# mLSTM head loop: reload of the output-gate tile, count of the transposed-result copies, and PE filler work around the result transpose

A Trainium2 kernel in raw Bass, reviewed for correctness before it was run.

## The reference

~~~python
import jax, jax.numpy as jnp
from jax import lax
import numpy as np
D_MODEL = 1024
BATCH = 1
SEQ = 1024
DEPTH = 1
N_MEM = 256
ML_HEADS = 4
ML_DIM = 1024
ML_HEAD_DIM = ML_DIM // ML_HEADS
ML_CHUNK = 128
HG_EXPAND = 128
HG_DIM = 1024
HG_HEADS = HG_DIM // HG_EXPAND
HG_VDIM = HG_DIM // HG_HEADS
HG_CHUNK = 64
X_HEADS = 4
X_HEAD_DIM = D_MODEL // X_HEADS
D_FF = 2816
CONV_W = 3
EPS = 1e-6
IN_SPLITS = (2 * ML_DIM, ML_DIM, ML_DIM, 4 * ML_HEADS,
             HG_DIM, HG_DIM, HG_DIM, HG_DIM, HG_DIM,
             D_MODEL, D_MODEL)
IN_DIM = 4 * ML_DIM + 4 * ML_HEADS + 5 * HG_DIM + 2 * D_MODEL
kernel_name = "hybrid_mlstm_hgrn2_gated_merge_encoder"
def rmsnorm(x, g):
    xf = x.astype(jnp.float32)
    y = xf * lax.rsqrt(jnp.mean(xf * xf, axis=-1, keepdims=True) + EPS)
    return (y * g.astype(jnp.float32)).astype(x.dtype)
def dwconv(x, w, b):
    c = x.shape[-1]
    k = w.shape[0]
    y = lax.conv_general_dilated(x, w[:, None, :].astype(x.dtype), window_strides=(1,),
                                 padding=[(k // 2, k // 2)],
                                 dimension_numbers=('NWC', 'WIO', 'NWC'),
                                 feature_group_count=c)
    return y + b.astype(x.dtype)
def to_heads(t, h):
    b, s, c = t.shape
    return t.reshape(b, s, h, c // h).transpose(0, 2, 1, 3)
def head_rmsnorm(t, g):
    b, h, s, d = t.shape
    t = t.transpose(0, 2, 1, 3)
    y = t * lax.rsqrt(jnp.mean(t * t, axis=-1, keepdims=True) + EPS)
    return y.reshape(b, s, h * d) * g.astype(jnp.float32)
def split_cols(t, sizes):
    out, o = [], 0
    for n in sizes:
        out.append(t[..., o:o + n])
        o += n
    return out
def to_chunks(t, l):
    nc = t.shape[2] // l
    return jnp.moveaxis(t.reshape(t.shape[:2] + (nc, l) + t.shape[3:]), 2, 0)
def from_chunks(t):
    t = jnp.moveaxis(t, 0, 2)
    return t.reshape(t.shape[:2] + (t.shape[2] * t.shape[3],) + t.shape[4:])
def mlstm_scan(q, k, v, log_i, log_f):
    b_, h_, s_, d = q.shape
    l = ML_CHUNK
    causal = jnp.tril(jnp.ones((l, l), dtype=bool))
    def step(carry, inp):
        c_st, n_st, m_st = carry
        qc, kc, vc, ic, fc = inp
        bcum = jnp.cumsum(fc, axis=-1)
        log_d = jnp.where(causal, bcum[..., :, None] - bcum[..., None, :] + ic[..., None, :], -jnp.inf)
        m_inter = bcum + m_st[..., None]
        m_t = jnp.maximum(m_inter, jnp.max(log_d, axis=-1))
        dmat = jnp.exp(log_d - m_t[..., None])
        sc = jnp.einsum('bhtd,bhsd->bhts', qc, kc) * dmat
        w_inter = jnp.exp(m_inter - m_t)
        num = jnp.einsum('bhts,bhsv->bhtv', sc, vc) + w_inter[..., None] * jnp.einsum('bhtk,bhkv->bhtv', qc, c_st)
        den = jnp.sum(sc, axis=-1) + w_inter * jnp.einsum('bhtk,bhk->bht', qc, n_st)
        hc = num / jnp.maximum(jnp.abs(den), jnp.exp(-m_t))[..., None]
        g_end = bcum[..., -1]
        log_w = g_end[..., None] - bcum + ic
        m_new = jnp.maximum(g_end + m_st, jnp.max(log_w, axis=-1))
        wgt = jnp.exp(log_w - m_new[..., None])
        decay = jnp.exp(g_end + m_st - m_new)
        c_new = decay[..., None, None] * c_st + jnp.einsum('bhs,bhsk,bhsv->bhkv', wgt, kc, vc)
        n_new = decay[..., None] * n_st + jnp.einsum('bhs,bhsk->bhk', wgt, kc)
        return (c_new, n_new, m_new), hc
    init = (jnp.zeros((b_, h_, d, d), jnp.float32), jnp.zeros((b_, h_, d), jnp.float32),
            jnp.zeros((b_, h_), jnp.float32))
    xs = (to_chunks(q, l), to_chunks(k, l), to_chunks(v, l), to_chunks(log_i, l), to_chunks(log_f, l))
    _, hs = lax.scan(step, init, xs)
    return from_chunks(hs)
def hgrn2_scan(q, k, v, log_f):
    b_, h_, s_, dk = q.shape
    dv = v.shape[-1]
    l = HG_CHUNK
    causal = jnp.tril(jnp.ones((l, l), dtype=bool))[:, :, None]
    def step(s_st, inp):
        qc, kc, vc, fc = inp
        bcum = jnp.cumsum(fc, axis=-2)
        rel = bcum[:, :, :, None, :] - bcum[:, :, None, :, :]
        dec = jnp.exp(jnp.where(causal, rel, -jnp.inf))
        att = jnp.einsum('bhtk,bhtsk,bhsk->bhts', qc, dec, kc)
        oc = jnp.einsum('bhts,bhsv->bhtv', att, vc) + jnp.einsum('bhtk,bhkv->bhtv', qc * jnp.exp(bcum), s_st)
        b_end = bcum[:, :, -1]
        kd = kc * jnp.exp(b_end[:, :, None] - bcum)
        s_new = jnp.exp(b_end)[..., None] * s_st + jnp.einsum('bhsk,bhsv->bhkv', kd, vc)
        return s_new, oc
    init = jnp.zeros((b_, h_, dk, dv), jnp.float32)
    xs = (to_chunks(q, l), to_chunks(k, l), to_chunks(v, l), to_chunks(log_f, l))
    _, os_ = lax.scan(step, init, xs)
    return from_chunks(os_)
def flip(t):
    return jnp.flip(t, axis=2)
def setup_inputs(seed: int = 0) -> dict:
    key = jax.random.key(seed)
    ks = jax.random.split(key, 26)
    f32 = jnp.float32
    def nrm(k, shape, scale):
        return jax.random.normal(k, shape, f32) * scale
    def gain(k, shape):
        return 1.0 + 0.02 * jax.random.normal(k, shape, f32)
    fbias_mask = jnp.array([0.0, 1.0, 0.0, 1.0], f32)[:, None]
    ml_gate_b = (fbias_mask * jnp.linspace(3.0, 6.0, ML_HEADS, dtype=f32)[None, :])[None] \
        + nrm(ks[6], (DEPTH, 4, ML_HEADS), 0.1)
    return {
        "x": nrm(ks[0], (BATCH, SEQ, D_MODEL), 1.0),
        "mem": nrm(ks[1], (BATCH, N_MEM, D_MODEL), 1.0),
        "norm_mix_g": gain(ks[2], (DEPTH, D_MODEL)),
        "w_in": nrm(ks[3], (DEPTH, D_MODEL, IN_DIM), D_MODEL ** -0.5),
        "ml_conv_w": nrm(ks[4], (DEPTH, CONV_W, 2 * ML_DIM), CONV_W ** -0.5),
        "ml_conv_b": nrm(ks[5], (DEPTH, 2 * ML_DIM), 0.02),
        "ml_gate_b": ml_gate_b,
        "ml_norm_g": gain(ks[7], (DEPTH, ML_DIM)),
        "hg_lb": nrm(ks[8], (2, DEPTH + 1, HG_DIM), 0.1),
        "hg_norm_g": gain(ks[9], (DEPTH, HG_DIM)),
        "w_branch_m": nrm(ks[10], (DEPTH, ML_DIM, D_MODEL), ML_DIM ** -0.5),
        "w_branch_h": nrm(ks[11], (DEPTH, HG_DIM, D_MODEL), HG_DIM ** -0.5),
        "w_out": nrm(ks[12], (DEPTH, D_MODEL, D_MODEL), D_MODEL ** -0.5),
        "norm_x_g": gain(ks[13], (DEPTH, D_MODEL)),
        "norm_mem_g": gain(ks[14], (DEPTH, D_MODEL)),
        "w_q_x": nrm(ks[15], (DEPTH, D_MODEL, D_MODEL), D_MODEL ** -0.5),
        "w_kv_x": nrm(ks[16], (DEPTH, D_MODEL, 2 * D_MODEL), D_MODEL ** -0.5),
        "w_o_x": nrm(ks[17], (DEPTH, D_MODEL, D_MODEL), D_MODEL ** -0.5),
        "norm_ffn_g": gain(ks[18], (DEPTH, D_MODEL)),
        "w_up": nrm(ks[19], (DEPTH, D_MODEL, 2 * D_FF), D_MODEL ** -0.5),
        "ffn_conv_w": nrm(ks[20], (DEPTH, CONV_W, D_FF), CONV_W ** -0.5),
        "ffn_conv_b": nrm(ks[21], (DEPTH, D_FF), 0.02),
        "w_down": nrm(ks[22], (DEPTH, D_FF, D_MODEL), D_FF ** -0.5),
        "norm_final_g": gain(ks[23], (D_MODEL,)),
    }
def reference(x, mem, norm_mix_g, w_in, ml_conv_w, ml_conv_b, ml_gate_b, ml_norm_g, hg_lb,
              hg_norm_g, w_branch_m, w_branch_h, w_out, norm_x_g, norm_mem_g, w_q_x, w_kv_x,
              w_o_x, norm_ffn_g, w_up, ffn_conv_w, ffn_conv_b, w_down, norm_final_g):
    f32 = jnp.float32
    dt = x.dtype
    bsz, seq, _ = x.shape
    lb_all = jnp.cumsum(jax.nn.softmax(hg_lb.astype(f32), axis=1), axis=1)
    for l in range(DEPTH):
        z = rmsnorm(x, norm_mix_g[l])
        proj = z @ w_in[l]
        (ml_qk, ml_v, ml_o, ml_g, hg_q, hg_ff, hg_fb, hg_i, hg_g,
         gate_m, gate_h) = split_cols(proj, IN_SPLITS)
        qk = jax.nn.silu(dwconv(ml_qk, ml_conv_w[l], ml_conv_b[l]))
        q_m = to_heads(qk[..., :ML_DIM], ML_HEADS).astype(f32)
        k_m = to_heads(qk[..., ML_DIM:], ML_HEADS).astype(f32) * (ML_HEAD_DIM ** -0.5)
        v_m = to_heads(ml_v, ML_HEADS).astype(f32)
        gates = (ml_g.reshape(bsz, seq, 4, ML_HEADS) + ml_gate_b[l].astype(dt)).astype(f32)
        gates = gates.transpose(2, 0, 3, 1)
        h_fwd = mlstm_scan(q_m, k_m, v_m, gates[0], jax.nn.log_sigmoid(gates[1]))
        h_bwd = flip(mlstm_scan(flip(q_m), flip(k_m), flip(v_m), flip(gates[2]),
                                flip(jax.nn.log_sigmoid(gates[3]))))
        y_m = (head_rmsnorm(h_fwd + h_bwd, ml_norm_g[l]) * jax.nn.sigmoid(ml_o.astype(f32))).astype(dt)
        lb = lb_all[:, l].reshape(2, HG_HEADS, 1, HG_EXPAND)
        q_h = to_heads(jax.nn.silu(hg_q), HG_HEADS).astype(f32)
        v_h = to_heads(hg_i, HG_HEADS).astype(f32)
        f_fwd = lb[0] + (1.0 - lb[0]) * jax.nn.sigmoid(to_heads(hg_ff, HG_HEADS).astype(f32))
        f_bwd = lb[1] + (1.0 - lb[1]) * jax.nn.sigmoid(to_heads(hg_fb, HG_HEADS).astype(f32))
        o_fwd = hgrn2_scan(q_h, 1.0 - f_fwd, v_h, jnp.log(f_fwd))
        o_bwd = flip(hgrn2_scan(flip(q_h), flip(1.0 - f_bwd), flip(v_h), flip(jnp.log(f_bwd))))
        y_h = (head_rmsnorm(o_fwd + o_bwd, hg_norm_g[l]) * jax.nn.silu(hg_g.astype(f32))).astype(dt)
        merged = jax.nn.sigmoid(gate_m) * (y_m @ w_branch_m[l]) + jax.nn.sigmoid(gate_h) * (y_h @ w_branch_h[l])
        x = x + merged @ w_out[l]
        u = rmsnorm(x, norm_x_g[l])
        mn = rmsnorm(mem, norm_mem_g[l])
        q_x = (u @ w_q_x[l]).reshape(bsz, seq, X_HEADS, X_HEAD_DIM)
        kv = (mn @ w_kv_x[l]).reshape(bsz, N_MEM, 2, X_HEADS, X_HEAD_DIM)
        scores = jnp.einsum('bshd,bmhd->bhsm', q_x.astype(f32), kv[:, :, 0].astype(f32)) * (X_HEAD_DIM ** -0.5)
        probs = jax.nn.softmax(scores, axis=-1).astype(dt)
        att = jnp.einsum('bhsm,bmhd->bshd', probs, kv[:, :, 1]).reshape(bsz, seq, D_MODEL)
        x = x + att @ w_o_x[l]
        u = rmsnorm(x, norm_ffn_g[l])
        up = u @ w_up[l]
        a = dwconv(up[..., :D_FF], ffn_conv_w[l], ffn_conv_b[l])
        x = x + (jax.nn.gelu(a) * up[..., D_FF:]) @ w_down[l]
    return rmsnorm(x, norm_final_g)
_drawn_inputs = setup_inputs
def setup_inputs(seed=0):
    import zlib
    import numpy as np
    out = dict(_drawn_inputs(seed))
    spreads = {}
    factors = {'norm_mix_g': 3.933,
     'ml_conv_b': 64.0,
     'ml_norm_g': 21.671,
     'hg_lb': 8.0,
     'hg_norm_g': 8.0,
     'norm_x_g': 8.0,
     'norm_mem_g': 8.0,
     'norm_ffn_g': 14.424,
     'ffn_conv_b': 19.316,
     'norm_final_g': 8.441}
    for name, (base, spread) in spreads.items():
        noise = np.random.default_rng([zlib.crc32(name.encode()), seed]).standard_normal(out[name].shape)
        drawn = base * np.exp(spread * noise) if base else spread * noise
        out[name] = __import__('jax').numpy.asarray(drawn.astype(out[name].dtype))
    for name, factor in factors.items():
        out[name] = (out[name] * factor).astype(out[name].dtype)
    return out
~~~

## The kernel before

This version passed the check below.

Parts that the change does not touch are left out, as marked.

~~~python
from contextlib import ExitStack
import concourse.bass as bass
from concourse import mybir
ALU = mybir.AluOpType
ACT = mybir.ActivationFunctionType
F32 = mybir.dt.float32
F32R = mybir.dt.float32r
U8 = mybir.dt.uint8
AX_X = mybir.AxisListType.X
P = 128
D = 1024
T = 1024
M = 256
KT = D // P
NT = T // P
HALF = T // 2
BC = 256
FF = 2816
EPS = 1e-6
ML_HEADS, HG_HEADS, X_HEADS = 4, 8, 4
XN = 6
LEVELS = 7
ROWS = 36
BWD = 32
GATE_COL = 4096
HG_T_COL, HG_N_COL, MERGE_COL = 4112, 7184, 9232
# ... lines 27 to 40 left out
KV = 8
FIRST_UNITS = KV + 2
B_HGT = KV + 1
B_HGN = B_HGT + 12
B_ML = B_HGN + 8
B_GATE = B_ML + 16
B_BRANCH = B_GATE + 8
B_OUT = B_BRANCH + 8
B_Q = B_OUT + 4
B_O = B_Q + 4
B_FF = B_O + 4
NFF = FF // BC
FF_TURNS = (NFF - 3) // 2
# ... lines 54 to 68 left out
class Line:
    def __init__(self, eng, sem):
        self.eng, self.sem, self.n = eng, sem, 0
    def __call__(self, ins):
        self.n += 1
        ins.then_inc(self.sem, 1)
        self.eng.wait_ge(self.sem, self.n)
    def free(self, ins):
        self.n += 1
        ins.then_inc(self.sem, 1)
# ... lines 79 to 99 left out
def build(nc, A, out):
# ... lines 101 to 104 left out
    with ExitStack() as ctx:
        def sb(name, shape, dt=F32, c=ctx):
            return c.enter_context(nc.sbuf_tensor(name, shape, dt))
        def sem(name):
            return ctx.enter_context(nc.semaphore(name))
        def dram(name, shape):
            return nc.dram_tensor(name, shape, F32, kind="Internal").ap()
# ... lines 112 to 179 left out
        with ExitStack() as c:
# ... lines 181 to 183 left out
            Y = sb("Y", [P, 2, T], F32, c)
            tot = sb("tot", [P, 2 * (T - NT)], F32, c)
            X = sb("X", [P, 2, T], F32, c)
# ... lines 187 to 193 left out
        with ExitStack() as c:
# ... lines 195 to 206 left out
            C = sb("C", [P, 2, 2, BC + 1], F32, c)
# ... lines 208 to 218 left out
        with ExitStack() as c:
            acc = sb("acc", [P, NT, D], F32, c)
            with ExitStack() as c1:
                kx = sb("kx", [P, 8, M], F32, c1)
                vx = sb("vx", [P, 2, D], F32, c1)
                with ExitStack() as c2:
                    PT = sb("PT", [P, 2, T], F32, c2)
# ... lines 226 to 237 left out
        ps = ctx.enter_context(nc.psum_tensor("ps", [P, 8, 512], F32))
# ... lines 239 to 262 left out
        m_w_ld = [sem("m_w_ld%d" % k) for k in range(2)]
        m_og, m_y, m_yt, m_ytc, m_st, op_hi, op_lo, gt_ld0 = [
            sem(n) for n in ("m_og", "m_y", "m_yt", "m_ytc", "m_st", "op_hi", "op_lo", "gt_ld0")]
        gt_ld1, gt_sig, br_done, br_st0, br_st1, kx_ld, a_sc, a_mx = [
            sem(n) for n in ("gt_ld1", "gt_sig", "br_done", "br_st0", "br_st1", "kx_ld", "a_sc", "a_mx")]
# ... lines 268 to 362 left out
        def _(pool):
# ... lines 364 to 464 left out
                    pool.wait_ge(h_yt, HG_HEADS)
                    for k in range(2):
                        load_rows(wrow, 1, 0, k, m_w_ld[k])
            load_q(0)
            pool.wait_ge(st[0], 16 * 21)
            pool.wait_ge(st[1], 16 * 20)
            load_v(0)
            hg_pool(0, False)
            with pool.Fori(1, HG_HEADS - 1) as h:
                hg_pool(h, False)
            hg_pool(HG_HEADS - 1, True)
            pool.wait_ge(conv_st, 256)
            pool.wait_ge(h_y, HG_HEADS)
            pool.wait_ge(h_st, 128)
            pool.wait_ge(st[0], 16 * 29)
            pool.wait_ge(st[1], 16 * 28)
            def ml_pool(j, first, last=False):
                line.restart()
                pool.wait_ge(m_kn, j + 1)
                pool.wait_ge(m_sel, j + 1)
                for s in range(NT):
                    jump = NT - 1 - 2 * s
                    if s:
                        if s == 1:
                            pool.wait_ge(m_q_ld, j * 16 + 16)
                        if s in (1, NT // 2):
                            pool.wait_ge(m_w_ld[s // 4], j * 32 + 32)
                        if s >= 3:
                            pool.wait_ge(m_in, j * NT + s - 1)
                        pool.tensor_tensor(view(qw, s % 2 * 4 * P, [2 * P, 2], [P, 2], [1, P]),
                                           view(mq, s * P, [jump * P, 2], [T, 2], [1, P]),
                                           view(wrow, s * P, [T + jump * P, 2], [0, 2], [1, P]), ALU.mult).then_inc(m_qw, 1)
                    if s < NT - 1:
                        if s >= 2:
                            pool.wait_ge(m_ub, j * (NT - 1) + s - 1)
                        pool.tensor_tensor(kw[:, s % 2], view(kN, s * BC, [jump * BC, 2], [1, BC]),
                                           view(hcol, 2 * NT + 2 * s, [2 * jump + 1, 2], [0, BC]), ALU.mult).then_inc(m_kw, 1)
                    if s == 0:
                        if not first:
                            pool.wait_ge(m_st, j * 16)
                        pool.dma_start(mo[:], mN[:, ml_cols(j, 1)].rearrange("(c p) n -> p c n", p=P)).then_inc(m_o_ld, 16)
                        if not last:
                            pool.wait_ge(m_sc, j + 1)
                            load_mk(j + 1)
                        else:
                            pool.wait_ge(m_sc, ML_HEADS)
                            pool.wait_ge(h_st, 128)
                            pool.dma_start(mk[:], yT_d[D:D + BC, :].rearrange("(k p) t -> p k t", p=P)).then_inc(y_ld, 16)
                    if s == NT // 2 and not last:
                        pool.wait_ge(m_in, j * NT + NT // 2)
                        load_rows(Em, 0, j + 1, 0, m_e_ld[0])
                        pool.wait_ge(m_qw, j * (NT - 1) + NT // 2 - 1)
                        load_rows(wrow, 1, j + 1, 0, m_w_ld[0])
                if not last:
                    pool.wait_ge(m_qw, j * (NT - 1) + NT - 1)
                    load_mq(j + 1)
                    load_rows(wrow, 1, j + 1, 1, m_w_ld[1])
                    pool.wait_ge(m_in, j * NT + NT)
                    load_rows(Em, 0, j + 1, 1, m_e_ld[1])
                    load_mv(j + 1)
                pool.wait_ge(m_ss, j + 1)
                line(pool.tensor_tensor(rstd[:, 1], ss[:, 1], per_ml[:].to_broadcast([P, 8]), ALU.mult))
                line(pool.tensor_tensor(rstd[:, 1], rstd[:, 1], eps_col[:].to_broadcast([P, 8]), ALU.add))
                signal(pool, pool.tensor_tensor(rstd[:, 1], rstd[:, 1], negh[:].to_broadcast([P, 8]), ALU.pow), m_rs, j + 1)
            ml_pool(0, True)
            with pool.Fori(1, ML_HEADS - 1) as j:
                ml_pool(j, False)
            ml_pool(ML_HEADS - 1, False, True)
            def operand_loads(dst, src, tiles, loaded):
                for k in tiles:
                    pool.dma_start(dst[:, k], src[k * P:(k + 1) * P, :]).then_inc(loaded[k], 16)
            def gate_loads(q):
                j, kind, c = q // 4, 1 - q // 2 % 2, q % 2
                r = kind * D + j * BC + c * P
                pool.dma_start(gt[:, q % 2], mgT[r:r + P, :]).then_inc(gt_ld[q % 2], 16)
# ... lines 540 to 580 left out
        def _(act):
# ... lines 582 to 626 left out
            for w in range(2, len(NORM0)):
# ... lines 628 to 635 left out
                if w == 2:
                    act.wait_ge(col_tr, 1)
                    line.free(act.activation(colT[:, 0:112], ps[:, 3, 0:112], ACT.Copy))
                    signal(act, act.activation(colT[:, 112:200], ps[:, 3, P:P + 88], ACT.Copy), col_ready, 1)
            split_hi(Blk(KV + 1))
# ... lines 641 to 678 left out
            for b in range(2):
                ins = act.activation(qc[:, 12 * b:12 * b + 12],
                                     view(ps, (4 + b) * 512, [ROWS, 12], [BWD, 2], [1, 4]), ACT.Copy)
                line.free(ins)
            line(act.activation(decb[:].rearrange("p c d h -> p (c d h)"), ps[:, 6, 0:64], ACT.Copy))
            act.sem_inc(grow_act, 2)
# ... lines 685 to 790 left out
            def ml_act(j, step, last=False):
# ... lines 792 to 805 left out
                def squares(s):
                    act.wait_ge(m_hm, j * NT + s + 1)
                    for d, c in ((0, s), (1, NT - 1 - s)):
# ... lines 809 to 811 left out
                        elif d:
                            line(ins)
                        else:
                            line.free(ins)
                for s in range(NT - 1):
                    if s == 1:
                        split_hi(b[1])
                    if s == 5:
                        split_hi(b[1].ahead(1))
                    if s > NT // 2:
                        squares(s - 1)
                    if s < 6:
                        gate_unit(s)
                    if s == 3:
                        act.wait_ge(m_o_ld, j * 16 + 16)
                        signal(act, act.activation(mo[:], mo[:], ACT.Sigmoid), m_og, j + 1)
                    if s == NT // 2 and not last:
                        decay_exp(j + 1, 0)
                if last:
                    act.wait_ge(y_ld, 16)
                    act.wait_ge(m_kw, ML_HEADS * (NT - 1))
                    signal(act, act.activation(y_hi[:], mk[:], ACT.Copy), y_cut, 1)
                squares(NT - 2)
                squares(NT - 1)
                gate_unit(6)
                if not last:
                    token_keys(j + 1)
                    decay_exp(j + 1, 1)
                else:
                    gate_unit(7)
                    for p in range(2):
                        operand_hi(p, a_hi, a_raw, p + 2)
                act.wait_ge(m_yt, j + 1)
                staged = mo[:].rearrange("p c n -> p (c n)").rearrange("p (k t) -> p k t", k=2)
                for k in range(2):
                    o = (4 + 2 * k if last else 2 + 4 * k) * 512
                    ins = act.activation(staged[:, k], psw[:, o:o + D], ACT.Copy, scale=gcol[:, k:k + 1])
                    if k:
                        signal(act, ins, m_ytc, j + 1)
                    else:
                        line.free(ins)
                act.dma_start(yT_d[at(rowy, BC), :].rearrange("(k p) t -> p k t", p=P), staged).then_inc(m_st, 16)
                if not last:
                    gate_unit(7)
            token_keys(0)
            ml_act(0, 0)
            with act.Fori(1, ML_HEADS - 1) as j:
                ml_act(j, 2)
            ml_act(ML_HEADS - 1, 2, True)
            for p in range(2, KT):
                operand_hi(p, a_hi, a_raw, (p + 2) % KT)
            q = 0
            for n in range(8):
                split_hi(Blk(B_BRANCH + n + 1))
                if n == 0:
                    for k in range(KT):
                        operand_hi(KT + k, b_hi, b_raw)
                        if k == 1:
                            for u in range(4):
                                if u % 2 == 0:
                                    act.wait_ge(st[u // 2], 16 * (37 - u // 2))
                                unit_out(Blk(B_BRANCH), u)
                if n == 7:
                    for k in range(KT - 2):
                        operand_hi(2 * KT + k, a_hi, a_raw)
                for c in range(2):
                    act.wait_ge(gt_ld[q % 2], 16 * (q // 2 + 1))
                    signal(act, act.activation(gt[:, q % 2], gt[:, q % 2], ACT.Sigmoid), gt_sig, q + 1)
                    if n:
                        act.wait_ge(br_done, q - 1)
                        unit_out(Blk(B_BRANCH + n), 2 * c)
                        unit_out(Blk(B_BRANCH + n), 2 * c + 1)
                    if n % 2:
                        act.wait_ge(br_done, q + 1)
                    if n == 7:
                        signal(act, act.activation(a_hi[:, KT - 2 + c], mg[:, c], ACT.Copy), op_hi, 3 * KT - 1 + c)
                    elif n % 2:
                        r = (n // 2) * BC + c * P
# ... lines 890 to 993 left out
        def _(dve):
# ... lines 995 to 1035 left out
            for k in range(4):
                split_lo(Blk(B_HGT + k + 1))
                if k == 0:
                    dve.wait_ge(grow_ld, 64)
                    for d in range(2):
                        r = slice(BWD * d, BWD * d + 4)
                        line.free(dve.tensor_scalar(gi[r], gi[r], gate_bias[r, 0:1], None, ALU.add))
                        line(dve.tensor_scalar(gf[r], gf[r], gate_bias[r, 1:2], None, ALU.add))
                    signal(dve, dve.scalar_tensor_tensor(gw[:, 0], gf[:], -1.0, gf[:], ALU.mult, ALU.min), grow_dve, 1)
                if k == 1:
                    dve.wait_ge(grow_act, 1)
                    line(dve.scalar_tensor_tensor(gf[:], gf[:], 0.0, gw[:, 1], ALU.min, ALU.subtract))
                    F_, B_ = slice(0, 4), slice(BWD, BWD + 4)
                    line.free(dve.tensor_tensor_scan(gm[F_], gf[F_], gi[F_], 0.0, ALU.add, ALU.max))
                    line.free(dve.tensor_tensor_scan(gm[B_, ::-1], gf[B_, ::-1], gi[B_, ::-1], 0.0, ALU.add, ALU.max))
                    line.free(dve.tensor_tensor_scan(gbc[F_], greset[F_], gf[F_], 0.0, ALU.mult, ALU.add))
                    line(dve.tensor_tensor_scan(gbc[B_, ::-1], greset[B_, ::-1], gf[B_, ::-1], 0.0, ALU.mult, ALU.add))
                    line(dve.tensor_tensor(gi[:], gi[:], gbc[:], ALU.subtract))
                    line(dve.tensor_tensor(gbc[:], gbc[:], gm[:], ALU.subtract))
                    line.free(dve.tensor_copy(gms[F_, 1:NT], gm[F_, P - 1:T - P:P]))
                    line.free(dve.tensor_copy(gms[B_, 0:NT - 1], gm[B_, P::P]))
                    line.free(dve.tensor_copy(gre[F_], gbc[F_, P - 1::P]))
                    line(dve.tensor_copy(gre[B_], gbc[B_, 0::P]))
                    c3 = lambda a: a.rearrange("p (c t) -> p c t", c=NT)
                    bc = lambda a: a[:].rearrange("p (c o) -> p c o", o=1).to_broadcast([ROWS, NT, P])
                    line.free(dve.tensor_tensor(c3(gw[:, 0]), c3(gbc[:]), bc(gms), ALU.add))
                    line.free(dve.tensor_tensor(c3(gw[:, 2]), c3(gi[:]), bc(gre), ALU.add))
                    line.free(dve.tensor_scalar(gw[:, 1], gm[:], -1.0, None, ALU.mult))
                    signal(dve, dve.tensor_tensor(gdec[:], gre[:], gms[:], ALU.add), grow_dve, 2)
                if k == 2:
# ... lines 1066 to 1082 left out
            def hg_start(h):
                line.free(dve.tensor_copy(lb_h[:, 0], lb[:, :, at(h, 1)].rearrange("p d o -> p (d o)")))
                line(dve.tensor_copy(lb_h[:, 1], lb_rest[:, :, at(h, 1)].rearrange("p d o -> p (d o)")))
                dve.wait_ge(h_sgate, h + 1)
# ... lines 1087 to 1099 left out
            def head_cols(j):
                line.free(dve.tensor_copy(hcol[:], cols[:, 0:2, :, :, at(j, 1)].rearrange("p q c d o -> p q c (d o)")))
                signal(dve, dve.tensor_copy(hdec[:], decb[:, :, :, at(j, 1)].rearrange("p c d o -> p c (d o)")), m_sel, j + 1)
            def input_cols(j):
# ... lines 1104 to 1110 left out
            def hg_dve(h, step, last=False):
# ... lines 1112 to 1117 left out
                if step:
                    dve.wait_ge(h_ytc, h)
                line.free(dve.tensor_copy(gcol[:, 0:1], hg_g[:, at(h, 1)]))
                f2 = dve.snap(h * 2) if step else 0
                line.free(dve.tensor_copy(cw[:, :, 0:3].rearrange("p c w -> p w c"), mcw[:, :, at(f2, 2)]))
                line(dve.tensor_copy(cw[:, :, 3:4].rearrange("p c w -> p (c w)"), mcb[:, at(f2, 2)]))
                split_lo(bN)
# ... lines 1125 to 1160 left out
                U = lambda d, c: psw[:, 2048 + d * D + c * P:2048 + d * D + (c + 1) * P]
# ... lines 1162 to 1165 left out
                for k in range(1, NT - 1):
                    line.free(dve.scalar_tensor_tensor(Sall[:, 0, k + 1], Sall[:, 0, k], tot[:, o + NT + k:o + NT + k + 1], U(0, k), ALU.mult, ALU.add))
                    c = NT - 1 - k
                    ins = dve.scalar_tensor_tensor(Sall[:, 1, c - 1], Sall[:, 1, c], tot[:, o + c:o + c + 1], U(1, c), ALU.mult, ALU.add)
# ... lines 1170 to 1184 left out
                for c in range(NT):
                    ins = dve.scalar_tensor_tensor(qs[:, c * P:(c + 1) * P], psw[:, 2048 + c * P:2048 + (c + 1) * P], rstd[:, 1, c:c + 1],
                                                   gv[:, c], ALU.mult, ALU.mult)
                    if c < NT - 1:
                        line.free(ins)
                    else:
                        signal(dve, ins, h_y, h + 1)
# ... lines 1192 to 1207 left out
            def ml_dve(j, step, last=False):
                line.restart()
                b = [Blk(B_GATE, j, step), Blk(B_GATE + 1, j, step)]
                for h in range(2):
                    decayed_scores(j, h)
                if not step:
                    dve.wait_ge(h_st, 128)
                for s in range(NT):
                    g = j * NT + s
                    cf, cb = s, NT - 1 - s
                    step_c = 2 * (cb - cf) + 1
                    dve.wait_ge(m_in, g + 1)
                    raw_den = view(ps, 2 * 512 + BC, [512, 2])
                    line(dve.tensor_tensor(den[:, 0], raw_den, view(hcol, 2 * cf, [step_c, 2]), ALU.max))
                    line(dve.scalar_tensor_tensor(den[:, 0], raw_den, -1.0, den[:, 0], ALU.mult, ALU.max))
                    line(dve.reciprocal(den[:, 1], den[:, 0]))
                    for d, c in ((0, cf), (1, cb)):
                        if s < NT // 2:
                            ins = dve.tensor_scalar(Hm[:, c], ps[:, 2 + d, 0:BC], den[:, 1, d:d + 1], None, ALU.mult)
                        else:
                            ins = dve.scalar_tensor_tensor(Hm[:, c], ps[:, 2 + d, 0:BC], den[:, 1, d:d + 1], Hm[:, c], ALU.mult, ALU.add)
                        if d:
                            signal(dve, ins, m_hm, g + 1)
                        else:
                            line.free(ins)
                    if s < NT - 1:
                        for d, c, done in ((0, cf, m_uf), (1, cb, m_ub)):
                            dve.wait_ge(done, j * (NT - 1) + s + 1)
                            u = ps[:, 4 + 2 * d:6 + 2 * d, 0:BC + 1]
                            if s:
                                ins = dve.scalar_tensor_tensor(C[:, d], C[:, d], hdec[:, c, d:d + 1], u, ALU.mult, ALU.add)
                            else:
                                ins = dve.tensor_copy(C[:, d], u)
                            if d:
                                signal(dve, ins, m_c, j * (NT - 1) + s + 1)
                            else:
                                line.free(ins)
                    if s == 1:
                        split_lo(b[1])
                        if step:
                            dve.wait_ge(m_ytc, j)
                        f2 = dve.snap(j * 2) if step else 0
                        line(dve.tensor_copy(gcol[:], ml_g[:, at(f2, 2)]))
                    if s == NT // 2 and not last:
                        input_cols(j + 1)
                        decay_args(j + 1, 0)
                    if s == 5:
                        split_lo(b[1].ahead(1))
                if not last:
                    head_cols(j + 1)
                    decay_args(j + 1, 1)
                else:
                    dve.wait_ge(y_cut, 1)
                    signal(dve, dve.tensor_tensor(y_lo[:], mk[:], y_hi[:], ALU.subtract), y_sub, 1)
                dve.wait_ge(m_og, j + 1)
                dve.wait_ge(m_rs, j + 1)
                for c in range(NT):
                    ins = dve.scalar_tensor_tensor(Hm[:, c], Hm[:, c], rstd[:, 1, c:c + 1], mo[:, c], ALU.mult, ALU.mult)
                    if c < NT - 1:
                        line.free(ins)
                    else:
                        signal(dve, ins, m_y, j + 1)
            ml_dve(0, 0)
            with dve.Fori(1, ML_HEADS - 1) as j:
                ml_dve(j, 2)
            ml_dve(ML_HEADS - 1, 2, True)
            def operand_lo(o, hi, lo, loaded, k=None):
                k = o % KT if k is None else k
                dve.wait_ge(op_hi, o + 1)
                signal(dve, dve.tensor_tensor(lo[:, k], loaded[:, k], hi[:, k], ALU.subtract), op_lo, o + 1)
            for p in range(KT):
                operand_lo(p, a_hi, a_lo, a_raw, (p + 2) % KT)
            q = 0
            for n in range(8):
                split_lo(Blk(B_BRANCH + n + 1))
                if n == 0:
                    for k in range(KT):
                        operand_lo(KT + k, b_hi, b_lo, b_raw)
# ... lines 1286 to 1355 left out
            natural_add(B_O, 16)
            def down_adds(g, before, ks=range(16)):
                for k in ks:
                    dve.wait_ge(f_dn, g.times(16, k + 1 - 16 * before))
                    a = acc[:, k // 2, (k % 2) * HALF:(k % 2 + 1) * HALF]
                    signal(dve, dve.tensor_tensor(a, a, ps[:, 4 + k % 4], ALU.add), f_acc, g.times(16, k + 1 - 16 * before))
            def ff_dve(g, last=False):
                f = g.times(2)
                f = f if isinstance(f, int) else dve.snap(f)
                line.free(dve.tensor_copy(cw[:, :, 0:3].rearrange("p c w -> p w c"), fcw[:, :, at(f, 2)]))
                line(dve.tensor_copy(cw[:, :, 3:4].rearrange("p c w -> p (c w)"), fcb[:, at(f, 2)]))
                split_lo(g.up(1))
# ... lines 1368 to 1408 left out
        def _(pe):
# ... lines 1410 to 1414 left out
            W = (whi, wlo)
            def half_T(b, u, part, op, done=1):
                c, t = u // 2, u % 2
                if part == 0:
                    wait_bank(b, u)
                    if u == 0:
                        pe.wait_ge(w_lo, b.count())
                ks = range(4 * part, 4 * part + 4)
                for k in ks:
                    for q, (sw, mw) in enumerate(((0, 0), (0, 1), (1, 0))):
                        ins = pe.matmul(ps[:, u], W[sw][:, b.slot, k, c * P:(c + 1) * P], op[mw][:, k, t * HALF:(t + 1) * HALF],
                                        start=k == 0 and q == 0, stop=k == KT - 1 and q == 2)
                if part and done:
                    ins.then_inc(unit_done, done)
            def first_T(b, op, o0):
                pe.wait_ge(w_lo, b.count())
                for k in range(KT):
                    pe.wait_ge(op_lo, o0 + k + 1)
                    for u in range(4):
# ... lines 1434 to 1439 left out
                        if k == KT - 1:
                            ins.then_inc(unit_done, 1)
            def half_N(b, u, part, op, o0=None, ks=range(KT)):
                t = 2 * u + part
                if part == 0 and ks[0] == 0:
                    wait_bank(b, u)
                    if u == 0:
                        pe.wait_ge(w_lo, b.count())
                for k in ks:
                    if o0 is not None and u == part == 0:
                        pe.wait_ge(op_lo, o0 + k + 1)
                    for q, (sw, mw) in enumerate(((0, 0), (0, 1), (1, 0))):
                        ins = pe.matmul(ps[:, u, part * BC:(part + 1) * BC], op[sw][:, k, t * P:(t + 1) * P], W[mw][:, b.slot, k],
                                        start=k == 0 and q == 0, stop=k == KT - 1 and q == 2)
                if part and ks[-1] == KT - 1:
                    ins.then_inc(unit_done, 1)
            def whole(fn, b, op):
# ... lines 1457 to 1522 left out
            def hg_pe(h, step):
                bT, bN = Blk(B_ML, h, step), Blk(B_ML + 1, h, step)
                chunk = lambda t, c: t[:, c * P:(c + 1) * P]
                pair = lambda k, c: psw[:, 2048 + k * D + c * P:2048 + k * D + (c + 1) * P]
                fill = iter([(half_T, bT, u, p) for u in range(4) for p in range(2)] + [(half_N, bN, u, p) for u in range(4) for p in range(2)])
                def dense(n=1):
                    for _ in range(n):
                        f, b, u, p = next(fill)
                        f(b, u, p, opA)
                pe.wait_ge(h_ksum, h + 1)
# ... lines 1533 to 1537 left out
                ins.then_inc(h_lv, 1)
                dense()
                for l in range(LEVELS):
                    hh = 1 << l
# ... lines 1542 to 1552 left out
                    ins.then_inc(h_lv, 1)
                    dense()
                pe.wait_ge(h_updy, h * LEVELS + LEVELS)
                pe.wait_ge(h_upd, h * LEVELS + LEVELS)
                for d in range(2):
# ... lines 1558 to 1560 left out
                    ins.then_inc(h_kdt, 1)
                    dense()
                pe.wait_ge(h_vld, h * 32 + 32)
                for d in range(2):
# ... lines 1565 to 1567 left out
                    ins.then_inc(h_u, 1)
                dense(2)
                pe.wait_ge(h_s, h + 1)
                for c in range(NT):
# ... lines 1572 to 1576 left out
                    for k, (l_, r_) in enumerate(parts):
                        ins = pe.matmul(pair(0, c), l_, r_, start=k == 0, stop=k == len(parts) - 1)
                ins.then_inc(h_o, 1)
                dense(3)
                pe.wait_ge(h_y, h + 1)
                for c in range(NT):
                    ins = pe.transpose(pair(1, c), chunk(qs, c), ident[:])
                ins.then_inc(h_yt, 1)
                dense()
            hg_pe(0, 0)
            with pe.Fori(1, HG_HEADS) as h:
                hg_pe(h, 2)
            def ml_scores(j):
                pe.wait_ge(m_q_ld, j * 16 + 16)
                pe.wait_ge(m_kn, j + 1)
                for c in range(NT):
                    o = 2048 + c * P
                    for k in range(2):
                        ins = pe.matmul(psw[:, o:o + P], mk[:, k, c * P:(c + 1) * P], mq[:, k, c * P:(c + 1) * P], start=k == 0, stop=k == 1)
                ins.then_inc(m_sc, 1)
            def ml_keys(j):
                pe.wait_ge(m_k_ld, j * 16 + 16)
                for c in range(NT):
                    for k in range(2):
                        o = 2048 + c * BC + k * P
                        ins = pe.transpose(psw[:, o:o + P], mk[:, k, c * P:(c + 1) * P], ident[:])
                ins.then_inc(m_kt, 1)
            def result_T(j, banks):
                pe.wait_ge(m_y, j + 1)
                for k in range(2):
                    for c in range(NT):
                        o = banks[k] * 512 + c * P
                        ins = pe.transpose(psw[:, o:o + P], Hm[:, c, k * P:(k + 1) * P], ident[:])
                ins.then_inc(m_yt, 1)
            def ml_pe(j, step, last=False):
                b = [Blk(B_GATE, j, step), Blk(B_GATE + 1, j, step)]
                fill = iter([(b[k], u, p) for k in range(2) for u in range(4) for p in range(2)])
                def dense():
                    b_, u, part = next(fill)
                    c, t = u // 2, u % 2
                    if part == 0:
                        pe.wait_ge(ev_done, b_.unit(u - 2))
                        if u == 0:
                            pe.wait_ge(w_lo, b_.count())
                    for k in range(4 * part, 4 * part + 4):
                        for q, (sw, mw) in enumerate(((0, 0), (0, 1), (1, 0))):
                            ins = pe.matmul(ps[:, u % 2], W[sw][:, b_.slot, k, c * P:(c + 1) * P], opA[mw][:, k, t * HALF:(t + 1) * HALF],
                                            start=k == 0 and q == 0, stop=k == KT - 1 and q == 2)
                    if part:
                        ins.then_inc(unit_done, 1)
                if not step:
                    ml_keys(0)
                    dense()
                    ml_scores(0)
                    dense()
                    pe.wait_ge(ev_done, b[0].unit(-1))
                    pe.wait_ge(m_one, 1)
                pe.wait_ge(m_v_ld, j * 16 + 16)
                for s in range(NT):
                    g, u7 = j * NT + s, j * (NT - 1) + s
                    if s:
                        pe.wait_ge(m_qw, u7)
                        pe.wait_ge(m_c, u7)
                        pe.wait_ge(m_hm, g)
                        for d in range(2):
                            for k in range(2):
                                pe.matmul(ps[:, 2 + d, 0:BC + 1], qw[:, s % 2, d, k], C[:, d, k], start=k == 0, stop=False)
                    elif step:
                        pe.wait_ge(m_ytc, j)
                    if s in (0, NT // 2):
                        pe.wait_ge(m_p, j * 2 + s // 4 + 1)
                    for d, c in ((0, s), (1, NT - 1 - s)):
                        ins = pe.matmul(ps[:, 2 + d, 0:BC + 1], Em[:, d, c * P:(c + 1) * P], mv[:, c], start=s == 0, stop=True)
                    ins.then_inc(m_in, 1)
                    if s >= (1 if step else 3):
                        dense()
                    if s < NT - 1:
                        pe.wait_ge(m_kw, u7 + 1)
                        if s == 0:
                            pe.wait_ge(m_p, j * 2 + 2)
                        for d, c, done in ((0, s, m_uf), (1, NT - 1 - s, m_ub)):
                            for k in range(2):
                                ins = pe.matmul(ps[:, 4 + 2 * d + k, 0:BC + 1], kw[:, s % 2, d, k * P:(k + 1) * P], mv[:, c], start=True, stop=True)
                            ins.then_inc(done, 1)
                        dense()
                if not last:
                    ml_keys(j + 1)
                    dense()
                    ml_scores(j + 1)
                    result_T(j, (2, 6))
                dense()
                if last:
                    dense()
            pe.wait_ge(h_ytc, HG_HEADS)
            pe.wait_ge(h_y, HG_HEADS)
            ml_pe(0, 0)
            with pe.Fori(1, ML_HEADS - 1) as j:
                ml_pe(j, 2)
            ml_pe(ML_HEADS - 1, 2, True)
            def branch_first(b):
                pe.wait_ge(w_lo, b.count())
                pe.wait_ge(y_sub, 1)
                pe.wait_ge(m_hm, ML_HEADS * NT)
                for k in range(KT):
                    op = (y_hi, y_lo) if k < 2 else opA
                    if k == 2:
                        result_T(ML_HEADS - 1, (4, 6))
                    if k >= 2:
                        pe.wait_ge(op_lo, k - 1)
                    for u in (2, 3, 0, 1) if k == 0 else range(4):
                        if k == u == 0:
                            pe.wait_ge(ev_done, b.unit(-1))
                        c, t = u // 2, u % 2
                        for q, (sw, mw) in enumerate(((0, 0), (0, 1), (1, 0))):
                            ins = pe.matmul(ps[:, u], W[sw][:, b.slot, k, c * P:(c + 1) * P], op[mw][:, k, t * HALF:(t + 1) * HALF],
                                            start=k == 0 and q == 0, stop=k == KT - 1 and q == 2)
                        if k == KT - 1:
                            ins.then_inc(unit_done, 1)
                    if k == 1:
                        ins.then_inc(y_rd, 1)
            branch_first(Blk(B_BRANCH))
            first_T(Blk(B_BRANCH + 1), opB, KT)
            for n in range(2, 8):
                whole(half_T, Blk(B_BRANCH + n), opB if n % 2 else opA)
            def natural(b0, o0, w0):
                for part, ks in ((0, range(KT - 2)), (0, range(KT - 2, KT)), (1, range(KT))):
                    for u in range(4):
                        half_N(Blk(b0), u, part, opA, o0, ks)
                for n in range(1, 4):
                    for u in range(4):
                        for part in range(2):
                            half_N(Blk(b0 + n), u, part, opA)
                            if n == 3 and (u, part) >= (1, 1):
                                norm_tr(w0 + 2 * u + part - 3, na)
            natural(B_OUT, 2 * KT, 10)
            for j in range(X_HEADS):
                b = Blk(B_Q + j)
                if j == 0:
                    pe.wait_ge(n_lo, 14)
                    pe.wait_ge(w_lo, b.count())
                    for u in (0, 2, 1, 3):
                        if u == 1:
                            pe.wait_ge(n_lo, 18)
                        for part in range(2):
                            half_T(b, u, part, opA, (1, 2, 0, 1)[u])
                            if u == 0 or (u, part) == (2, 0):
                                norm_tr(15 + part + u, na)
                    pe.wait_ge(kx_ld, 32)
                fill = iter([(Blk(B_Q + j + 1), u, p) for u in range(4) for p in range(2)] if j + 1 < X_HEADS else [])
                def dense():
                    for f in fill:
                        half_T(*f, opA)
                        break
# ... lines 1730 to 1750 left out
                for t in range(NT):
                    r = NT * j + t
                    if t < NT - 1:
                        dense()
                    pe.wait_ge(a_nrm, r + 1)
                    if t >= 2:
# ... lines 1757 to 1772 left out
                ins.then_inc(a_att, 1)
                dense()
            natural(B_O, 3 * KT, 18)
            wd = [w_[:, :, :, :].rearrange("p s k n -> p s (k n)").rearrange("p s (k n) -> p s k n", k=2) for w_ in W]
            HH = (h_hi, h_lo)
# ... lines 1778 to 1821 left out
_INS = ["x", "mem", "norm_mix_g", "w_in", "ml_conv_w", "ml_conv_b", "ml_gate_b", "ml_norm_g", "hg_lb", "hg_norm_g",
# ... lines 1823 to 1841 left out
def kernel(**inputs):
# ... lines 1843 to 1848 left out
    aps = {n: nc.dram_tensor(f"in_{n}", a.shape, mybir.dt.from_np(a.dtype), kind="ExternalInput").ap()
           for n, a in arrays.items()}
    out = nc.dram_tensor("out_x", (1, T, D), F32, kind="ExternalOutput").ap()
# ... lines 1852 to 1855 left out
~~~

## The change

The change shortens the hand-over from one mLSTM head to the next. ACT signals each half of the transposed-result copy separately, so PE can reuse banks 2 and 3 as soon as the first half is out and waits for the second half only before it writes banks 4 to 7. Pool issues the first two steps' products before it blocks on the previous head's store. PE splits the last dense half-unit around the result transpose, so that some of that work covers the wait for `m_y`.

~~~diff
--- before.py
+++ after.py
@@ -498,9 +498,9 @@
                         if s >= 2:
                             pool.wait_ge(m_ub, j * (NT - 1) + s - 1)
                         pool.tensor_tensor(kw[:, s % 2], view(kN, s * BC, [jump * BC, 2], [1, BC]),
                                            view(hcol, 2 * NT + 2 * s, [2 * jump + 1, 2], [0, BC]), ALU.mult).then_inc(m_kw, 1)
-                    if s == 0:
+                    if s == 1:
                         if not first:
                             pool.wait_ge(m_st, j * 16)
                         pool.dma_start(mo[:], mN[:, ml_cols(j, 1)].rearrange("(c p) n -> p c n", p=P)).then_inc(m_o_ld, 16)
                         if not last:
@@ -845,12 +845,9 @@
                 staged = mo[:].rearrange("p c n -> p (c n)").rearrange("p (k t) -> p k t", k=2)
                 for k in range(2):
                     o = (4 + 2 * k if last else 2 + 4 * k) * 512
                     ins = act.activation(staged[:, k], psw[:, o:o + D], ACT.Copy, scale=gcol[:, k:k + 1])
-                    if k:
-                        signal(act, ins, m_ytc, j + 1)
-                    else:
-                        line.free(ins)
+                    signal(act, ins, m_ytc, j * 2 + 1 + k)
                 act.dma_start(yT_d[at(rowy, BC), :].rearrange("(k p) t -> p k t", p=P), staged).then_inc(m_st, 16)
                 if not last:
                     gate_unit(7)
             token_keys(0)
@@ -1244,9 +1241,9 @@
                                 line.free(ins)
                     if s == 1:
                         split_lo(b[1])
                         if step:
-                            dve.wait_ge(m_ytc, j)
+                            dve.wait_ge(m_ytc, j * 2)
                         f2 = dve.snap(j * 2) if step else 0
                         line(dve.tensor_copy(gcol[:], ml_g[:, at(f2, 2)]))
                     if s == NT // 2 and not last:
                         input_cols(j + 1)
@@ -1610,21 +1607,23 @@
                 ins.then_inc(m_yt, 1)
             def ml_pe(j, step, last=False):
                 b = [Blk(B_GATE, j, step), Blk(B_GATE + 1, j, step)]
                 fill = iter([(b[k], u, p) for k in range(2) for u in range(4) for p in range(2)])
-                def dense():
-                    b_, u, part = next(fill)
+                def piece(b_, u, part, ks):
                     c, t = u // 2, u % 2
-                    if part == 0:
+                    if ks[0] == 0:
                         pe.wait_ge(ev_done, b_.unit(u - 2))
                         if u == 0:
                             pe.wait_ge(w_lo, b_.count())
-                    for k in range(4 * part, 4 * part + 4):
+                    for k in ks:
                         for q, (sw, mw) in enumerate(((0, 0), (0, 1), (1, 0))):
                             ins = pe.matmul(ps[:, u % 2], W[sw][:, b_.slot, k, c * P:(c + 1) * P], opA[mw][:, k, t * HALF:(t + 1) * HALF],
                                             start=k == 0 and q == 0, stop=k == KT - 1 and q == 2)
-                    if part:
+                    if ks[-1] == KT - 1:
                         ins.then_inc(unit_done, 1)
+                def dense():
+                    b_, u, part = next(fill)
+                    piece(b_, u, part, range(4 * part, 4 * part + 4))
                 if not step:
                     ml_keys(0)
                     dense()
                     ml_scores(0)
@@ -1641,9 +1640,9 @@
                         for d in range(2):
                             for k in range(2):
                                 pe.matmul(ps[:, 2 + d, 0:BC + 1], qw[:, s % 2, d, k], C[:, d, k], start=k == 0, stop=False)
                     elif step:
-                        pe.wait_ge(m_ytc, j)
+                        pe.wait_ge(m_ytc, j * 2 - 1)
                     if s in (0, NT // 2):
                         pe.wait_ge(m_p, j * 2 + s // 4 + 1)
                     for d, c in ((0, s), (1, NT - 1 - s)):
                         ins = pe.matmul(ps[:, 2 + d, 0:BC + 1], Em[:, d, c * P:(c + 1) * P], mv[:, c], start=s == 0, stop=True)
@@ -1653,8 +1652,10 @@
                     if s < NT - 1:
                         pe.wait_ge(m_kw, u7 + 1)
                         if s == 0:
                             pe.wait_ge(m_p, j * 2 + 2)
+                            if step:
+                                pe.wait_ge(m_ytc, j * 2)
                         for d, c, done in ((0, s, m_uf), (1, NT - 1 - s, m_ub)):
                             for k in range(2):
                                 ins = pe.matmul(ps[:, 4 + 2 * d + k, 0:BC + 1], kw[:, s % 2, d, k * P:(k + 1) * P], mv[:, c], start=True, stop=True)
                             ins.then_inc(done, 1)
@@ -1662,11 +1663,14 @@
                 if not last:
                     ml_keys(j + 1)
                     dense()
                     ml_scores(j + 1)
+                    rest = next(fill)
+                    piece(*rest, range(KT // 2, 3 * KT // 4))
                     result_T(j, (2, 6))
-                dense()
-                if last:
+                    piece(*rest, range(3 * KT // 4, KT))
+                else:
+                    dense()
                     dense()
             pe.wait_ge(h_ytc, HG_HEADS)
             pe.wait_ge(h_y, HG_HEADS)
             ml_pe(0, 0)
~~~

## The check

The check is the build for the chip, then a run in the instruction-level simulator with its race detector on. The run must end, and the outputs must be finite and agree with the reference within bounds. The ways it can end:

A. it passes
B. a data race: two accesses to the same memory (SBUF, PSUM or DRAM) that nothing orders, a PSUM bank conflict among them
C. a semaphore race: a wait that different increments can meet, or an increment or clear that is not ordered with a wait and can change what the wait sees
D. deadlock or hang: instructions wait on each other for ever, whether the build finds the cycle, the simulator stops, or the run times out
E. NaN or inf turns up in an output or on the way
F. wrong values: finite, but they differ from the reference by more than the check allows
G. a read of memory that was never written or still holds another tile's data, or an access out of bounds
H. the build refuses the kernel: no space, an operand or instruction that the hardware rules do not allow, or a check of the builder such as low-precision accumulation
I. the chip stops the program with an error

## The review, before the run

**`m_ytc` counts.** ACT now increments twice per head through `signal(act, ins, m_ytc, j * 2 + 1 + k)`. Head j leaves the count at 2j+2, and four heads end at 8. ACT is the only producer and increments in order.
- PE at step 0 of head j waits for `j * 2 - 1`, the first copy of head j-1. That gives 1, 3, 5 for j = 1, 2, 3.
- PE before the updates waits for `j * 2`, the second copy of head j-1.
- DVE waits for `j * 2` before it rewrites `gcol`, so both scaled copies have read it.
- The count cannot run ahead, because the next increment needs `m_yt` of the current head.

**PSUM banks 2, 3, 6 and 7.** `result_T(j, (2, 6))` puts k=0 in banks 2–3 and k=1 in banks 6–7, since eight 128-column chunks fill two banks. ACT reads at `(2 + 4 * k) * 512`, in that same order.
- The step 0 matmuls into `ps[:, 2 + d, 0:BC + 1]` touch banks 2 and 3 only, so the first signal suffices. ACT may still be reading 6–7, which are other banks.
- The updates write `4 + 2 * d + k`, banks 4 to 7. They follow `m_p >= j * 2 + 2` (scores in 4–5 consumed) and the new `m_ytc` wait.
- DVE reads the updates in 4–7 only after `m_uf` and `m_ub`, so it inherits that order.
- The last head uses banks 4–7. `branch_first` accumulates in 0–3.

**Dense pieces.** There are 16 entries in `fill`.
- Head 0 uses 2 + 5 + 7 = 14, then one after `ml_keys`, then `rest`.
- Middle heads use 7 + 7 = 14, then one, then `rest`.
- The last head uses 14, then two in the `else`.
- `rest` is `(b[1], 3, 1)`. Its ranges are k = 4, 5 and then 6, 7, so k covers 0 to 7 once. Neither range starts at 0, so no wait or `start` repeats. Only the range ending at 7 increments `unit_done`.
- The open group sits in bank 1. The transposes between the two ranges start groups in 2, 3, 6 and 7, so no written-bits of bank 1 are cleared.

**Moved loads.** `mo` still waits for `m_st >= j * 16`, the store that read it last. `mk` still waits for `m_sc`. ACT needs `m_o_ld` only at step 3, and PE needs `m_k_ld` only at the end of the head. The `m_sc` wait still precedes `load_mq(j + 1)`.

**Products now issued before the `m_st` and `m_sc` waits.** These are step 1's `qw` and `kw`, both in slot 1.
- The previous readers of slot 1 are step 7 for `qw` and step 5 for `kw`. Pool's wait for `m_in >= j * NT + NT` at the end of the previous head covers both, as PE completes in order.
- In head 0 the memory may have belonged to the HGRN2 phase. Pool has waited for `conv_st`, `h_y`, `h_st`, `m_kn` and `m_sel`. `m_kn` follows PE's `ml_keys(0)`, after `h_ytc` and `h_y`. Step 0's `kw` was already written under those waits.

**Deadlock.** Pool at step 1 waits for ACT's store of head j-1. That needs `m_yt`, then `m_y`, then `m_rs`, which Pool signalled before it entered head j. PE waits for ACT's second copy, and ACT waits for nothing from PE between the two copies. `gate_unit(7)` comes after the store and needs only the tail of `rest`. No cycle exists.

**ACT line counter.** The first copy leaves `line.free` and now waits on its own increment. The store is issued after both waits. Within a head no `line(...)` follows the copies, and the next head starts with `line.restart()`.

**Builder and numerics.** Expressions such as `j * NT + s - 1` are already used in waits, so `j * 2 - 1` is nothing new. The accumulation order within each unit is unchanged, so values should not move.

**Least trust.** A wait on `m_ytc` in an omitted part, still using one count per head, would now pass too early. Every visible wait was rescaled. The later consumers of the last head need the store's `m_st` anyway, which is a stronger condition. Next in doubt is head 0's earlier `qw` write over reused SBUF.

Chances: A 88%, B 5%, C 2%, D 2%, E 0.5%, F 1%, G 0.5%, H 0.5%, I 0.5%.

Forecast: A

## The result

The version passed the check. It also gave the right result on a Trainium2 chip.

## An earlier try

An earlier version of this change failed with a data race:

~~~text
PsumBankConflict: PSUM bank conflict (core 0): PE WRITE(ps) and the earlier Activation READ(ps) both use PSUM bank 6, partitions 0-31, and nothing orders them: the earlier instruction is Activation instruction #469 and engine PE is only synchronized with Activation instructions through #468. Two engines may not access one 2048-byte PSUM bank within the same 32-partition quadrant at the same time, reads included and whether or not their bytes overlap (here partitions 0-127 on Activation and 0-127 on PE): the bank is one single-ported RAM per partition and the hardware does not arbitrate. On trn2 the NEFF runs to completion and NRT reports TRAINIUM_NC_ERROR_TYPE_PSUM_COLLISION (NRT_EXEC_COMPLETED_WITH_ERR, code 1004), a colliding read can return corrupted data and a colliding Activation or DVE write is mostly dropped; measured for every pairing of a PE write, an Activation read or write and a DVE read or write in one block, clean across quadrants and across banks. Order the two with a semaphore wait, or put them on different banks. (neuron-cc's scheduler fences such pairs, in a pass concourse does not run; Tile serializes the accesses to each PSUM bank.)
[cut]
~~~

From that version to this one:

~~~diff
--- before.py
+++ after.py
@@ -1647,18 +1647,20 @@
                     for d, c in ((0, s), (1, NT - 1 - s)):
                         ins = pe.matmul(ps[:, 2 + d, 0:BC + 1], Em[:, d, c * P:(c + 1) * P], mv[:, c], start=s == 0, stop=True)
                     ins.then_inc(m_in, 1)
                     if s >= (1 if step else 3):
                         dense()
                     if s < NT - 1:
                         pe.wait_ge(m_kw, u7 + 1)
                         if s == 0:
                             pe.wait_ge(m_p, j * 2 + 2)
+                            if step:
+                                pe.wait_ge(m_ytc, j * 2)
                         for d, c, done in ((0, s, m_uf), (1, NT - 1 - s, m_ub)):
                             for k in range(2):
                                 ins = pe.matmul(ps[:, 4 + 2 * d + k, 0:BC + 1], kw[:, s % 2, d, k * P:(k + 1) * P], mv[:, c], start=True, stop=True)
                             ins.then_inc(done, 1)
                         dense()
                 if not last:
                     ml_keys(j + 1)
                     dense()
                     ml_scores(j + 1)
~~~

## Which parts matter

Each of these was run through the same check:

- the change without its part at lines 849 to 1248 (from `if k:`) of the kernel before: deadlocked ("DeadlockException: Deadlock detected! / simulate(): machine quiescent with 25 timeline(s) still parked — deadlock: /   core 0 I-14845: parked on SemWait { wait: SyncWait { sync_type: semaphore, id: 110, ant_name: Some("w_lo"), wait_mode: sem_ge_reg, wait_value: None, wait_reg: Some("SP_tmp_187") }, receive_overhead_ns: 0 }")
- the change without its part at lines 1645 to 1645 (from `pe.wait_ge(m_ytc, j)`) of the kernel before: failed with a data race ("PsumBankConflict: PSUM bank conflict (core 0): Activation READ(ps) and the earlier PE WRITE(ps) both use PSUM bank 2, partitions 0-31, and nothing orders them: the earlier instruction is PE instruction #7196 and engine Activation is only synchronized with PE instructions through #7189. Two engines may not access one 2048-byte PSUM bank within the same 32-partition quadrant at the same time, reads included and whether or not their bytes overlap (here partitions 0-127 on PE and 0-127 on Activation): the bank is one single-ported RAM per partition and the h")
- the change without its part at lines 1657 to 1668 (from `for d, c, done in ((0, s, m_uf), (1, NT - 1 - s, m_ub)):`) of the kernel before: failed with a data race ("PsumBankConflict: PSUM bank conflict (core 0): PE WRITE(ps) and the earlier Activation READ(ps) both use PSUM bank 6, partitions 0-31, and nothing orders them: the earlier instruction is Activation instruction #469 and engine PE is only synchronized with Activation instructions through #468. Two engines may not access one 2048-byte PSUM bank within the same 32-partition quadrant at the same time, reads included and whether or not their bytes overlap (here partitions 0-127 on Activation and 0-127 on PE): the bank is one single-ported RAM per partition and")

## Why

**Two waits for two halves of one copy.** `result_T(j, (2, 6))` puts the k=0 half in banks 2–3 and the k=1 half in banks 6–7. ACT copies them out in that order and signals each with `signal(act, ins, m_ytc, j * 2 + 1 + k)`. Head j therefore raises `m_ytc` to 2j+1 and then 2j+2.

- *Banks 2–3.* The step 0 matmuls of head j write `ps[:, 2 + d, 0:BC + 1]`, banks 2 and 3. `pe.wait_ge(m_ytc, j * 2 - 1)` requires the first copy of head j-1. The run without this part kept `pe.wait_ge(m_ytc, j)` and failed with a PE write and an ACT read unordered on bank 2. For j=1 the old number happens to be right, since both forms give 1. For j=2 it asks for 2, which head 0 already supplied, while 3 is needed. For j=3 it asks for 3, while 5 is needed.
- *Banks 4–7.* The step 0 updates write `ps[:, 4 + 2 * d + k, 0:BC + 1]`. The first copy says nothing about banks 6–7, so the added `pe.wait_ge(m_ytc, j * 2)` under `if step:` orders them behind the second copy. The earlier try lacked only these two lines and failed on bank 6, with PE synchronized through ACT instruction #468 but not #469. The run without the part at 1657 to 1668 also reverts the split around `result_T`, and it failed with the same report. The earlier try shows that the wait alone cures it.

**Counts on both sides.** Without the part at lines 849 to 1248, ACT again makes one increment per head (DVE's wait goes back to `j` with it), and the run deadlocked. By the code, PE stands at step 0 of head 1, before the updates, and waits for `m_ytc >= 2`, but head 0 raised it only to 1. The next increment is at the end of ACT's head 1, after `act.wait_ge(m_yt, j + 1)`. That wait needs `result_T(1, ...)`, which comes after the step loop in PE's code. So PE waits for ACT, and ACT waits for a later PE instruction. The printed part of the message names only SP parked on `w_lo`, so this chain is read from the code and the message does not show it.

**`gcol`.** ACT's two copies read `gcol[:, k:k + 1]`, and DVE rewrites it after `dve.wait_ge(m_ytc, j * 2)`. By step 1, DVE has also waited for step 0's `m_uf` and `m_ub`, which PE raises after its own wait for `j * 2`. The order is thus given twice. Leaving the DVE wait alone at `j` was not run.

**The split filler.** `rest` is the sixteenth entry, `(b[1], 3, 1)`. Its ranges are k=4, 5 and k=6, 7. Neither starts at 0, so `start` is not set again, and only the second ends at `KT - 1` and increments `unit_done`. The group is open in bank 1 while the transposes write banks 2, 3, 6 and 7, so their starts cannot clear its written-bits. On the chip, issuing `result_T` into bank 1, or repeating k=4, would give wrong sums (not run).

**Pool's later loads.** With `if s == 1:`, step 1's `qw` and `kw` are issued before the `m_st` and `m_sc` waits. From head 1 on, their slot 1 was last read in steps 7 and 5 of the previous head, and Pool has already passed `pool.wait_ge(m_in, j * NT + NT)`. The store it then waits for needs `m_rs`, which Pool signalled before it entered this head.

**Not settled.** No run leaves out Pool's move or the filler split alone. Among the runs, those two rest on the whole version's pass in the check and its right result on a chip. No timing is shown.

## On a chip

The version also gave the right result on a Trainium2 chip, so correctness there does not rest on the simulator alone. How often it was run and whether the hand-over became faster are not shown. The Trainium skill's page on PSUM says colliding reads near the edge of an overlap can return wrong data without an error, so the ordering argument carries more weight than a single clean run.

## The review in hindsight

The forecast was right. The deciding step was to map each copy to its banks and then each wait to a copy: "ACT may still be reading 6–7, which are other banks", followed by "The updates write `4 + 2 * d + k`, banks 4 to 7. They follow `m_p >= j * 2 + 2` (scores in 4–5 consumed) and the new `m_ytc` wait." That second wait is exactly what the earlier try lacked. Working out 1, 3, 5 for the first wait closed the bank 2 race that appears when the old count is kept.

One statement went further than the text shown: "The first copy leaves `line.free` and now waits on its own increment." The body of `signal` is in a left-out part. Its count argument suggests such a wait but does not prove it. The bank argument does not depend on such a wait. It needs each copy to raise `m_ytc` itself, and the earlier try's report, which orders PE through ACT #468 but not #469, agrees with that.

The review did not ask which waits were redundant. The DVE wait for `gcol` is also implied by PE's wait through `m_uf` and `m_ub`, while the check failed with the first PE wait left at `j` and with the second left out.

## What to carry to other kernels

When one completion signal is split into two, list the PSUM banks each part frees. Then check that every later access to each bank by another engine, reads included, waits for the part that frees it; here the first half freed banks 2–3 but left 6–7 in use. Rescale every wait together with the increments and test the numbers beyond the first trip, since `j` and `j * 2 - 1` agree at j=1 and part at j=2. A consumer rescaled without its producer can stop the kernel, and a producer rescaled without its consumer can let the consumer pass early.
